# A change to a kernel

A Trainium2 kernel in Tile for eight cores. Each change is traced through the code before it is run; then its result is given, and at the end why.

## The inputs

From the reference program:

~~~python
D_MODEL = 1024
BATCH = 1
SEQ = 512
DEPTH = 2
HEAD_DIM = 64
N_HEADS = D_MODEL // HEAD_DIM
N_MIXERS = 2
N_RWKV = (DEPTH + 1) // 2
N_FOX = DEPTH // 2
RWKV_DECAY_LORA = 64
RWKV_AAA_LORA = 64
RWKV_GATE_LORA = 128
GN_EPS = 64e-5
Q_BLOCK = 128
N_EXPERTS = 16
N_GROUPS = 4
EXPERTS_PER_GROUP = N_EXPERTS // N_GROUPS
TOP_K = 2
D_EXPERT = 512
EXPERT_BLOCK = 128
LN_EPS = 1e-5
ALPHA = (2 * DEPTH) ** 0.25
BETA = (8 * DEPTH) ** -0.25
kernel_name = "hybrid_rwkv7_fox_sharedrouter_moe_deepnorm"
_drawn_inputs = setup_float32
def setup_float32(seed: int = 0) -> dict:
    key = jax.random.key(0)
    ks = jax.random.split(key, 32)
    D, H, N, L_A, L_B = D_MODEL, N_HEADS, HEAD_DIM, N_RWKV, N_FOX
    nrm = lambda i, shape, sc: jax.random.normal(ks[i], shape, jnp.float32) * sc
    unif = lambda i, shape: jax.random.uniform(ks[i], shape, jnp.float32)
    inv = D ** -0.5
    v_cols = jnp.concatenate([jnp.ones((2 * D,)), jnp.full((D,), BETA), jnp.ones((H,))]).astype(jnp.float32)
    return {
        "x": nrm(0, (BATCH, SEQ, D), 1.0),
        "rw_mix": unif(1, (L_A, 6, D)),
        "rw_wr": nrm(2, (L_A, D, D), inv),
        "rw_wk": nrm(3, (L_A, D, D), inv),
        "rw_wv": nrm(4, (L_A, D, D), inv * BETA),
        "rw_wo": nrm(5, (L_A, D, D), inv * BETA),
        "rw_w0": -6.0 + 5.0 * unif(6, (L_A, D)),
        "rw_w1": nrm(7, (L_A, D, RWKV_DECAY_LORA), inv),
        "rw_w2": nrm(8, (L_A, RWKV_DECAY_LORA, D), 0.1 * RWKV_DECAY_LORA ** -0.5),
        "rw_a0": nrm(9, (L_A, D), 0.1),
        "rw_a1": nrm(10, (L_A, D, RWKV_AAA_LORA), inv),
        "rw_a2": nrm(11, (L_A, RWKV_AAA_LORA, D), 0.1 * RWKV_AAA_LORA ** -0.5),
        "rw_g1": nrm(12, (L_A, D, RWKV_GATE_LORA), inv),
        "rw_g2": nrm(13, (L_A, RWKV_GATE_LORA, D), RWKV_GATE_LORA ** -0.5),
        "rw_kk": 0.85 + nrm(14, (L_A, D), 0.05),
        "rw_ka": 1.0 + nrm(15, (L_A, D), 0.05),
        "rw_rk": nrm(16, (L_A, H, N), 0.1),
        "rw_gn_g": 1.0 + nrm(17, (L_A, D), 0.02),
        "rw_gn_b": nrm(18, (L_A, D), 0.02),
        "fx_w_in": nrm(19, (L_B, D, 3 * D + H), inv) * v_cols,
        "fx_b_f": 3.0 + nrm(20, (L_B, H), 0.5),
        "fx_wo": nrm(21, (L_B, D, D), inv * BETA),
        "router_w": nrm(22, (D, N_EXPERTS), inv),
        "router_bias": nrm(23, (N_EXPERTS,), 0.01),
        "moe_w_gate": nrm(24, (DEPTH, N_EXPERTS, D, D_EXPERT), inv * BETA),
        "moe_w_up": nrm(25, (DEPTH, N_EXPERTS, D, D_EXPERT), inv * BETA),
        "moe_w_down": nrm(26, (DEPTH, N_EXPERTS, D_EXPERT, D), D_EXPERT ** -0.5 * BETA),
        "ln_g": 1.0 + nrm(27, (DEPTH, 2, D), 0.02),
        "ln_b": nrm(28, (DEPTH, 2, D), 0.02),
    }
def setup_float32(seed=0):
    import zlib
    import numpy as np
    out = dict(_drawn_inputs(seed))
    spreads = {}
    factors = {'rw_w1': 8.0,
     'rw_w2': 8.0,
     'rw_a0': 5.776,
     'rw_a1': 6.151,
     'rw_a2': 6.462,
     'rw_kk': 5.909,
     'rw_ka': 5.362,
     'rw_rk': 2.668,
     'rw_gn_g': 71.776,
     'rw_gn_b': 69.248,
     'fx_b_f': 32.328,
     'router_bias': 16.482}
    for name, (base, spread) in spreads.items():
        noise = np.random.default_rng([zlib.crc32(name.encode()), seed]).standard_normal(out[name].shape)
        drawn = base * np.exp(spread * noise) if base else spread * noise
        out[name] = __import__('jax').numpy.asarray(drawn.astype(out[name].dtype))
    for name, factor in factors.items():
        out[name] = (out[name] * factor).astype(out[name].dtype)
    return out
def setup_inputs():
    return {k: jnp.asarray(v).astype(jnp.bfloat16) for k, v in setup_float32(0).items()}
~~~

## The kernel

This version passes the check below. Parts that the changes do not touch are left out, as marked.

~~~python
import math
from contextlib import ExitStack
import numpy as np
import ml_dtypes
from concourse import mybir
import concourse.bass as bass
from concourse.kernels.custom_comms.mesh import tile_mesh_allgather_device, tile_mesh_alltoall_device
DBG = {}
DBGON = False
BF = mybir.dt.bfloat16
F32 = mybir.dt.float32
ALU = mybir.AluOpType
ACT = mybir.ActivationFunctionType
AX = mybir.AxisListType
G8 = [list(range(8))]
ALL8 = ("core_a", "core_b", "hbm")
ALPHA = math.sqrt(2.0)
KAPPA = math.exp(-0.5)
LN_EPS = 1e-5
GN_EPS = 64e-5
def input_shard_spec():
    return {
# ... lines 23 to 41 left out
    def add(name, a):
        nonlocal pos
        cols[name] = (pos, pos + a.shape[1])
        pos += a.shape[1]
        parts.append(a.astype(np.float32))
# ... lines 47 to 55 left out
        ev = np.array([j for j in range(128) if (j // b) % 2 == 0])
# ... lines 57 to 69 left out
def _eye():
    return np.concatenate([np.eye(128), np.stack([np.arange(128) < 64, np.arange(128) >= 64], 1) * 1.0, np.tile(np.arange(8)[None, :] > 0, (128, 1)) * 1.0], 1).astype(ml_dtypes.bfloat16)
def _consts32():
    i = np.arange(128)
    pair = ((i[:, None] % 64) == (i[None, :] % 64)) * 0.5
    triu = (i[:, None] <= i[None, :]) * 1.0
    ones = np.ones((128, 128))
    return np.concatenate([pair, triu, ones], 1).astype(np.float32)
def kernel(tc, ins, outs):
    nc = tc.nc
    V, S, P, T, SP = nc.vector, nc.scalar, nc.gpsimd, nc.tensor, nc.sync
    out = outs[0]
    mm = T.matmul
    with tc.sbuf_pool(name="w", bufs=1) as wp, ExitStack() as es:
        def sb(shape, dt, name):
            return wp.tile(shape, dt, name=name)
# ... lines 86 to 89 left out
        def sr(shape, dt, name):
            return rp.tile(shape, dt, name=name)
        def ps(shape, dt=F32, name="ps", tag="ps"):
            return pools[-1].tile(shape, dt, name=name, tag=tag, bufs=2 if tag == "fl" else None)
        def dbg(name, tile_, shape, dt):
            if not DBGON:
                return
            d = nc.dram_tensor("dbg_" + name, list(shape), dt)
            SP.dma_start(out=d[tuple(slice(None) for _ in shape)], in_=tile_[:])
            DBG["dbg_" + name] = 1
# ... lines 100 to 104 left out
        C = sb([128, cnp.shape[1]], BF, "C")
        C32 = sb([128, 384], F32, "C32")
        E0 = sb([128, 138], BF, "E0")
        def c_(name):
            a, b = cc[name]
            return C[:, a:b]
# ... lines 111 to 115 left out
        S.dma_start(out=xo_n[:], in_=ins["x"][0, bass.ds(pid_a * 64, 64), :])
        S.dma_start(out=xp_n[:], in_=ins["x"][0, bass.ds((pid_a * 64 + 511) & 511, 1), :])
# ... lines 118 to 130 left out
        def wload(t, n):
            SP.dma_start(out=t[:], in_=ins[n][0].rearrange("(p k) n -> p k n", p=128))
# ... lines 133 to 142 left out
        ET_ = mybir.EngineType
# ... lines 144 to 152 left out
        gneps = sr([128, 1], F32, "gneps")
# ... lines 154 to 166 left out
        V.tensor_copy(out=flag[:], in_=E0[:, bass.ds(pid_v + 130, 1)])
        eyeh = sr([128, 64], BF, "eyeh")
        V.tensor_copy(out=eyeh[0:64, :], in_=eye[0:64, 0:64])
        V.tensor_copy(out=eyeh[64:128, :], in_=eye[64:128, 64:128])
        def n4(t):
            return t.rearrange("p (n t) -> p n t", n=4)
        def b4(ap):
            return ap.unsqueeze(1).broadcast_to([128, 4, 128])
        def warm(n):
            pw = ps([128, 512], F32, "warm", "fl")
            for _ in range(n):
                mm(pw[:], lhsT=eye, rhs=zl[2, 0][:].rearrange("p n t -> p (n t)"), start=True, stop=True)
        def mixed(wt, j, n, name, eng):
            w_b = sr([128, 8, n], BF, name)
            eng.tensor_tensor(out=w_b[:], in0=wt[:], in1=mix[:, j, :].unsqueeze(2).broadcast_to([128, 8, n]), op=ALU.mult)
            return w_b
# ... lines 183 to 187 left out
        def zl_fill(bs):
            for b in bs:
                for h in range(2):
                    P.tensor_copy(out=zl[b, h][:], in_=b4(eye))
# ... lines 192 to 196 left out
        V.tensor_copy(out=xown[:], in_=pt[:])
        xa = sr([128, 8, 8, 64], BF, "xa")
        def scaled_b(wt, j, name, how):
            w_b = sr([128, 8, 128], BF, name + "b")
            how.tensor_tensor(out=w_b[:], in0=wt[:], in1=mix[:, j, :].unsqueeze(2).broadcast_to([128, 8, 128]), op=ALU.mult)
            return w_b
        def scaled_a(wt, w_b, name, eng):
            w_a = sr([128, 8, 128], BF, name + "a")
            eng.tensor_tensor(out=w_a[:], in0=wt[:], in1=w_b[:], op=ALU.subtract)
            return w_a, w_b
# ... lines 207 to 214 left out
        V.tensor_tensor(out=xx[:, :, 1:64], in0=xown[:, :, 0:63], in1=xown[:, :, 1:64], op=ALU.subtract)
        V.scalar_tensor_tensor(out=xx[:, :, 0], in0=pt1[:, :, 0], scalar=flag[:], in1=xown[:, :, 0], op0=ALU.mult, op1=ALU.subtract)
# ... lines 217 to 231 left out
        S.activation(out=lo_m[0:64, 0, :], in_=pl[0:64, :], func=ACT.Tanh)
        S.copy(out=lo_m[64:128, 0, :], in_=pl[64:128, :])
        S.activation(out=lo_t[:], in_=pl2[:], func=ACT.Tanh, scale=0.5)
        wkb = scaled_b(wk, 2, "swk", V)
        V.tensor_scalar(out=lo_m[:, 1, :], in0=lo_t[:], scalar1=0.5, scalar2=0.5, op0=ALU.mult, op1=ALU.add)
# ... lines 237 to 261 left out
        def load_moe(l, es=(0, 1)):
            for e in es:
                i = 2 * l + e
                for t, n in ((wg, "moe_w_gate"), (wu, "moe_w_up"), (wd, "moe_w_down")):
                    src = ins[n][l, bass.ds(pid_sp + 8 * e, 1)].rearrange("o (k p) n -> p (o k) n", p=128)
                    if t is wd:
                        for g in range(4):
                            c0 = 512 * (g % 2) + 256 * (g // 2)
                            src = ins[n][l, bass.ds(pid_sp + 8 * e, 1), :, c0 : c0 + 256].rearrange("o (k p) n -> p (o k) n", p=128)
                            SP.dma_start(out=t[i][:, :, 256 * g : 256 * g + 256], in_=src)
                        continue
                    SP.dma_start(out=t[i][:], in_=src)
# ... lines 274 to 278 left out
        gT = sb([128, 2, 2, 8], BF, "gT")
# ... lines 280 to 282 left out
        rw = sb([128, 8, 16], BF, "rw")
# ... lines 284 to 296 left out
        pf = sr([128, 12], F32, "pf")
        V.tensor_scalar(out=pf[:, 0:2], in0=pk[:, 0:2], scalar1=0.5, scalar2=None, op0=ALU.mult)
        V.tensor_copy(out=pf[:, 2:3], in_=pk[:, 2:3])
        V.tensor_scalar(out=pf[:, 3:4], in0=pk[:, 3:4], scalar1=0.5, scalar2=None, op0=ALU.mult)
        V.tensor_scalar(out=pf[:, 4:5], in0=pk[:, 3:4], scalar1=-0.5, scalar2=1.0, op0=ALU.mult, op1=ALU.add)
        wr_ = scaled_a(wr, scaled_b(wr, 0, "swr", V), "swr", V)
        def proj(wts, name):
            p_ = ps([128, 512], F32, name, "fl")
            todo = []
            def one(k):
                mm(p_[:], lhsT=wts[0][:, k, :], rhs=xa[:, :, k, :], start=k == 0, stop=False, skip_group_check=True)
            def two(k):
                mm(p_[:, 1:449].rearrange("p (r t) -> p r t", t=64), lhsT=wts[1][:, k, :], rhs=xa[:, 0:7, k, :], start=False, stop=False, skip_group_check=True)
                mm(p_[:, 449:512], lhsT=wts[1][:, k, :], rhs=xa[:, 7, k, 0:63], start=False, stop=k == 7, skip_group_check=True)
            todo = [(one, k) for k in range(8)] + [(two, k) for k in range(8)]
            def go(n):
                for _ in range(min(n, len(todo))):
                    f, k = todo.pop(0)
                    f(k)
            return p_, go
        kps, kgo = proj(wk_, "kps")
        kgo(8)
# ... lines 319 to 323 left out
        thw = sr([128, 512], F32, "thw")
        S.activation(out=thw[:], in_=wps[:].rearrange("p r t -> p (r t)"), func=ACT.Tanh, bias=pf[:, 0:1], scale=0.5)
        tha = sr([128, 512], BF, "tha")
        S.activation(out=tha[:], in_=aps[:].rearrange("p r t -> p (r t)"), func=ACT.Tanh, bias=pf[:, 1:2], scale=0.5)
        V.tensor_scalar(out=sg[:, :, 1:129], in0=thw[:].rearrange("p (n t) -> p n t", n=4), scalar1=0.5, scalar2=0.5, op0=ALU.mult, op1=ALU.add)
        cum = sr([128, 4, 129], F32, "cum")
        V.tensor_tensor_scan(out=cum[:].rearrange("p n t -> p (n t)"), data0=rst[:].rearrange("p n t -> p (n t)"), data1=sg[:].rearrange("p n t -> p (n t)"), initial=0.0, op0=ALU.mult, op1=ALU.add)
        cm = sr([128, 4, 129], F32, "cm")
        V.tensor_tensor(out=cm[:], in0=cum[:], in1=cum[:, :, 64:65].broadcast_to([128, 4, 129]), op=ALU.subtract)
        kkr = sr([128, 4, 128], BF, "kkr")
        S.activation(out=kkr[:], in_=n4(kps[:]), func=ACT.Copy, scale=pf[:, 2:3])
        Pe = sr([128, 4, 129], BF, "Pe")
        S.activation(out=Pe[:], in_=cm[:], func=ACT.Exp, scale=-KAPPA)
        Pi = sr([128, 4, 128], BF, "Pi")
        S.activation(out=Pi[:], in_=cm[:, :, 1:129], func=ACT.Exp, scale=KAPPA)
        pm = sr([128, 4], F32, "pm")
        pl_ = sr([128, 4], F32, "pl_")
        dsc = sr([128, 3], F32, "dsc")
        S.activation(out=pm[:], in_=cum[:, :, 64], func=ACT.Exp, scale=-KAPPA)
        S.activation(out=pl_[:], in_=cm[:, :, 128], func=ACT.Exp, scale=-KAPPA)
        S.preload_act_table_set("natural_log_exp_and_others")
        kkf = kkr[:].rearrange("p n t -> p (n t)")
        sq = sr([128, 512], BF, "sq")
        V.tensor_tensor(out=sq[:], in0=kkf, in1=kkf, op=ALU.mult)
        aa = sr([128, 512], BF, "aa")
        V.tensor_scalar(out=aa[:], in0=tha[:], scalar1=0.5, scalar2=0.5, op0=ALU.mult, op1=ALU.add)
        V.tensor_tensor(out=aa[:], in0=aa[:], in1=kkf, op=ALU.mult)
        rps, rgo = proj(wr_, "rps")
        rgo(4)
        def tpose(src, tag="ps", ns=range(4)):
            pt = ps([128, 4, 128], BF, "pt", tag)
            for n in ns:
                T.transpose(out=pt[:, n, :], in_=src[:, n, :], identity=eye)
            return pt
        pkt = tpose(kkr)
        ssp = ps([128, 4, 2], F32, "ssp")
# ... lines 360 to 362 left out
        V.tensor_scalar(out=r2[:], in0=ssp[:], scalar1=1e-24, scalar2=None, op0=ALU.max)
        V.reciprocal(out=r2[:], in_=r2[:])
        kkn = sr([128, 4, 2, 64], BF, "kkn")
        V.tensor_tensor(out=kkn[:], in0=pkt[:].rearrange("p n (h j) -> p n h j", h=2), in1=r2[:].unsqueeze(3).broadcast_to([128, 4, 2, 64]), op=ALU.mult)
        rgo(4)
        bT = sr([128, 4, 128], BF, "bT")
        V.tensor_tensor(out=bT[:], in0=n4(aa[:]), in1=Pi[:], op=ALU.mult)
# ... lines 370 to 372 left out
        KR = sr([128, 4, 2, 128], BF, "KR")
        V.tensor_tensor(out=KR[:, :, 0, :], in0=pkn[:], in1=Pe[:, :, 0:128], op=ALU.mult)
        rgo(3)
        t1 = sr([128, 512], BF, "t1")
        V.tensor_scalar(out=t1[:], in0=tha[:], scalar1=pf[:, 3:4], scalar2=pf[:, 4:5], op0=ALU.mult, op1=ALU.add)
        NIT, X, XT, p1s = [], [], [], []
        for h in range(2):
            hs = slice(64 * h, 64 * h + 64)
# ... lines 381 to 385 left out
        rsb = sr([128, 512], BF, "rsb")
        S.copy(out=rsb[:], in_=rps[:])
        for h in range(2):
            nit = sr([128, 4, 128], BF, "nit%d" % h)
# ... lines 390 to 392 left out
            V.tensor_tensor(out=xt[:], in0=nit[:], in1=b4(c_("xup")), op=ALU.mult)
            NIT.append(nit), XT.append(xt)
            if h == 0:
                kmod = sr([128, 512], BF, "kmod")
# ... lines 397 to 400 left out
        P.tensor_tensor(out=rkm[:], in0=rsb[:], in1=kmod[:], op=ALU.mult)
        V.tensor_tensor(out=KR[:, :, 1, :], in0=n4(rsb[:]), in1=Pe[:, :, 1:129], op=ALU.mult)
        vps, vgo = proj(wv_, "vps")
        vgo(5)
        for h in range(2):
            px = tpose(XT[h])
            x_ = sr([128, 4, 128], BF, "x%d" % h)
            S.copy(out=x_[:], in_=px[:])
            X.append(x_)
            if h == 0:
# ... lines 411 to 413 left out
        def v_ev():
            S.copy(out=vTs[:], in_=n4(vps[:]))
        def cent():
            p_ = ps([128, 4, 128], F32, "pvc", "fl")
            for n in range(4):
                mm(p_[:, n, :], lhsT=vTs[:, n, :], rhs=c_("cent"), start=True, stop=True)
            held["cent"] = p_
        def cent_ev():
            S.copy(out=vc[:], in_=held["cent"][:])
        MK = sr([128, 4, 2, 128], BF, "MK")
        GB = [[sr([128, 2, 2, 128], BF, "GB%d%d" % (h, half)) for half in range(2)] for h in range(2)]
        QT = [sr([128, 4, 128], BF, "QT%d" % h) for h in range(2)]
        btok = sr([128, 4, 128], BF, "btok")
        ktok = sr([128, 4, 128], BF, "ktok")
        blk = sr([128, 128], BF, "blk")
        P.tensor_copy(out=pf[:, 5:7], in_=pk[:, 5:7])
        P.tensor_scalar(out=blk[:], in0=c_("ones64"), scalar1=pk[:, 4:5], scalar2=None, op0=ALU.mult)
        P.tensor_tensor(out=dsc[:], in0=pl_[:, 0:3], in1=pm[:, 1:4], op=ALU.mult)
        gT_ = sr([128, 512], BF, "gT_")
        GT = sr([128, 512], BF, "GT")
        bonT = sr([128, 512], BF, "bonT")
        AT_ = sr([128, 512], BF, "AT_")
        yp = pools[0].tile([128, 2, 8, 64], F32, name="yp", tag="yp", bufs=1)
        held = {}
        def gram_b(h, half):
            hs = slice(64 * h, 64 * h + 64)
            p1 = ps([128, 2, 256], F32, "p1", "fl")
            for q in range(2):
                n = 2 * half + q
                mm(p1[:, q, :], lhsT=kT[hs, n, :], rhs=KR[hs, n].rearrange("p a t -> p (a t)"), start=True, stop=True)
            held["b", h, half] = p1
        def gram_b_ev(h, half, dve=False):
            p_ = held["b", h, half]
            o, m_ = GB[h][half][:].rearrange("p n a t -> p n (a t)"), c_("mask2").unsqueeze(1).broadcast_to([128, 2, 256])
            raw = sr([128, 2, 256], BF, "rawb%d%d" % (h, half))
            S.copy(out=raw[:], in_=p_[:])
            (V if dve else P).tensor_tensor(out=o, in0=raw[:], in1=m_, op=ALU.mult)
        def gram_q(h):
            hs = slice(64 * h, 64 * h + 64)
            p1 = ps([128, 4, 128], F32, "p1", "fl")
            for n in range(4):
                mm(p1[:, n, :], lhsT=bT[hs, n, :], rhs=KR[hs, n, 1, :], start=True, stop=True)
            held["q", h] = p1
        def gram_q_ev(h):
            raw = sr([128, 4, 128], BF, "rawq%d" % h)
            S.copy(out=raw[:], in_=held["q", h][:])
            P.tensor_tensor(out=QT[h][:], in0=raw[:], in1=b4(c_("upi")), op=ALU.mult)
        def tp(name, src, ns):
            held[name] = tpose(src, "fl" if name != "k" else "ps", ns)
        def tp_ev(name, dst):
            S.copy(out=dst[:, 0:3], in_=held[name][:, 0:3])
        def mv():
            p_ = ps([128, 4, 2, 64], F32, "mvp", "fl")
            for n in range(4):
                for h in range(2):
                    mm(p_[:, n, h, :], lhsT=GB[h][n // 2][:, n % 2, 0, :], rhs=vc[:, n, 64 * h : 64 * h + 64], start=True, stop=True)
            held["mv"] = p_
        def mv_ev():
            S.copy(out=MK[:, :, :, 0:64], in_=held["mv"][:])
        def k2_ev():
            S.copy(out=MK[:, 1:4, :, 64:128], in_=held["k2"][:, 1:4].rearrange("p n (h j) -> p n h j", h=2))
        def y_first(h):
            mm(yp[:, h, 0:4, :], lhsT=zero[:], rhs=vc[:, 0:2, :].rearrange("p n (a i) -> p (n a) i", a=2), start=True, stop=True, skip_group_check=True)
            for n in range(4):
                mm(yp[:, h, n, :], lhsT=GB[h][n // 2][:, n % 2, 1, :], rhs=vc[:, n, 64 * h : 64 * h + 64], start=False, stop=True, skip_group_check=True)
        def gate():
            p_ = ps([128, 8, 64], F32, "pg", "fl")
            mm(p_[:], lhsT=g2[:], rhs=lo_a[:, :, 1, :], start=True, stop=True)
            held["gate"] = p_
        def gate_ev():
            S.copy(out=gT_[:], in_=held["gate"][:].rearrange("p r t -> p (r t)"))
            S.mul(out=GT[:], in_=held["gate"][:].rearrange("p r t -> p (r t)"), mul=pf[:, 5:6])
        def bonus():
            p_ = ps([128, 512], F32, "pbo")
            mm(p_[:], lhsT=blk[:], rhs=rkm[:], start=True, stop=True)
            held["bon"] = p_
        def bonus_ev():
            V.tensor_tensor(out=bonT[:], in0=held["bon"][:], in1=vTs[:].rearrange("p n t -> p (n t)"), op=ALU.mult)
        def bonus_gate():
            P.tensor_scalar(out=bonT[:], in0=bonT[:], scalar1=pf[:, 6:7], scalar2=None, op0=ALU.add)
            P.tensor_tensor(out=AT_[:], in0=bonT[:], in1=gT_[:], op=ALU.mult)
        def c_first():
            p_ = ps([128, 3, 64], F32, "pcs", "fl")
            mm(p_[:], lhsT=zero[:], rhs=vc[:, 0:3, 0:64], start=True, stop=True, skip_group_check=True)
            for h in range(2):
                hs = slice(64 * h, 64 * h + 64)
                for n in range(3):
                    mm(p_[hs, n, :], lhsT=ktok[:, n, hs], rhs=vc[:, n, hs], start=False, stop=True, skip_group_check=True)
            held["pcs"] = p_
        def nothing():
            pass
        tk, tb, tt_ = (lambda: tp("k2", KR[:, :, 0, :], (1, 2, 3))), (lambda: tp("b", bT, (0, 1, 2))), (lambda: tp("k", kT, (0, 1, 2)))
        fill = {
            2: ([lambda: vgo(2)], [], [], [lambda: vgo(1), tb]),
            4: ([lambda: vgo(2)], [lambda: tp_ev("b", btok)], [], [lambda: vgo(1), tk]),
            8: ([lambda: vgo(2)], [k2_ev], [], [lambda: vgo(99), lambda: gram_b(0, 0), v_ev, lambda: gram_b_ev(0, 0)]),
            16: ([lambda: gram_b(0, 1)], [], [], [lambda: gram_b_ev(0, 1, True), cent, tt_]),
            32: ([lambda: gram_b(1, 0)], [cent_ev], [], [lambda: gram_b_ev(1, 0), lambda: gram_b(1, 1), lambda: tp_ev("k", ktok), lambda: gram_q(0)]),
            64: ([lambda: gram_q(1), bonus], [lambda: gram_b_ev(1, 1, True), lambda: gram_q_ev(0), lambda: gram_q_ev(1), mv], [], [mv_ev, bonus_ev]),
        }
        for b in (2, 4, 8, 16, 32, 64):
            def ev(t, par):
                return t[:].rearrange("p m (c two b) -> p m c two b", two=2, b=b)[:, :, :, par, :]
            def cb_(t):
                return t[:].rearrange("p m (c b) -> p m c b", b=b)
            lv = c_("lv%d" % b).rearrange("p (c b) -> p c b", b=b).unsqueeze(1).broadcast_to([128, 4, 64 // b, b])
            pzs = []
            for h in range(2):
                pz = ps([128, 4, 64], F32, "pz")
                for m in range(4):
                    mm(pz[:, m, :], lhsT=NIT[h][:, m, :], rhs=ev(X[h], 0)[:, m], start=True, stop=True)
                pzs.append(pz)
            for h in range(2):
                V.tensor_tensor(out=ev(zl[b, h], 0), in0=cb_(pzs[h]), in1=lv, op=ALU.mult)
            for f in fill[b][0]:
                f()
            for h in range(2):
                Z = zl[b, h]
                if b < 64:
                    px = ps([128, 4, 64], F32, "px")
                    for m in range(4):
                        mm(px[:, m, :], lhsT=XT[h][:, m, :], rhs=ev(Z, 0)[:, m], start=True, stop=True)
                py = ps([128, 4, 64], F32, "py")
                for m in range(4):
                    mm(py[:, m, :], lhsT=Z[:, m, :], rhs=ev(XT[h], 1)[:, m], start=True, stop=True)
                for f in fill[b][1 + h]:
                    f()
                if b < 64:
                    S.copy(out=ev(X[h], 0), in_=cb_(px))
                (S.copy if b == 64 and h else V.tensor_copy)(out=ev(XT[h], 1), in_=cb_(py))
            for f in fill[b][3]:
                f()
        gw = sb([128, 2, 2, 8, 16], BF, "gw")
        cw = sb([128, 2, 2, 16], F32, "cw")
        P.tensor_tensor(out=gw[:].rearrange("p a b k n -> p (a b) k n"), in0=rw[:].unsqueeze(1).broadcast_to([128, 4, 8, 16]), in1=gT[:].rearrange("p a b k -> p (a b) k").unsqueeze(3).broadcast_to([128, 4, 8, 16]), op=ALU.mult)
        NW = []
        for h in range(2):
            pw = ps([128, 4, 128], F32, "pw")
            for n in range(4):
                mm(pw[:, n, 0 : 128 if n else 64], lhsT=XT[h][:, n, :], rhs=MK[:, n, h, 0 : 128 if n else 64], start=True, stop=True)
            (y_first(0), y_first(1), c_first()) if h else None
            nw = sr([128, 4, 128], BF, "nw%d" % h)
            if h:
                S.mul(out=nw[:, 0, 0:64], in_=pw[:, 0, 0:64], mul=-1.0)
                S.mul(out=nw[:, 1:4], in_=pw[:, 1:4], mul=-1.0)
            else:
                V.tensor_scalar(out=nw[:, 0, 0:64], in0=pw[:, 0, 0:64], scalar1=-1.0, scalar2=None, op0=ALU.mult)
                V.tensor_scalar(out=nw[:, 1:4], in0=pw[:, 1:4], scalar1=-1.0, scalar2=None, op0=ALU.mult)
            NW.append(nw)
        pcs = held["pcs"]
        pa = ps([128, 2, 64], F32, "pa")
        pe = ps([128, 4, 128], F32, "pe")
        for h in range(2):
            hs = slice(64 * h, 64 * h + 64)
            for n in range(3):
                mm(pcs[hs, n, :], lhsT=btok[:, n, hs], rhs=NW[h][:, n, 0:64], start=False, stop=True, skip_group_check=True)
            for n in (1, 2):
                mm(pa[hs, n - 1, :], lhsT=NW[h][:, n, 64:128], rhs=btok[:, n, hs], start=True, stop=True)
        for h in range(2):
            hs = slice(64 * h, 64 * h + 64)
            for n in range(1, 4):
                mm(pe[hs, n, :], lhsT=NW[h][:, n, 64:128], rhs=QT[h][:, n, :], start=True, stop=True)
        gate()
        gate_ev()
        for h in range(2):
            for n in range(4):
                mm(yp[:, h, n, :], lhsT=QT[h][:, n, :], rhs=NW[h][:, n, 0:64], start=False, stop=True, skip_group_check=True)
        Cs = sr([128, 3, 64], F32, "Cs")
        ST = sr([128, 3, 64], BF, "ST")
        V.tensor_scalar(out=ST[:, 0, :], in0=pcs[:, 0, :], scalar1=dsc[:, 0:1], scalar2=None, op0=ALU.mult)
        AT = sr([128, 2, 64], BF, "AT")
        V.tensor_tensor(out=AT[:], in0=pa[:], in1=eyeh[:].unsqueeze(1).broadcast_to([128, 2, 64]), op=ALU.add)
        V.tensor_tensor(out=Cs[:, 1:3], in0=pcs[:, 1:3], in1=dsc[:, 1:3].unsqueeze(2).broadcast_to([128, 2, 64]), op=ALU.mult)
        ET = sr([128, 4, 128], BF, "ET")
        def et(a, b):
            V.tensor_tensor(out=ET[:, a:b], in0=pe[:, a:b], in1=KR[:, a:b, 1, :], op=ALU.add)
        def state(n):
            pst = ps([128, 64], F32, "pst")
            for h in range(2):
                hs = slice(64 * h, 64 * h + 64)
                mm(pst[hs, :], lhsT=AT[hs, n - 1, :], rhs=ST[hs, n - 1, :], start=True, stop=True, skip_group_check=True)
            V.scalar_tensor_tensor(out=ST[:, n, :], in0=pst[:], scalar=dsc[:, n : n + 1], in1=Cs[:, n, :], op0=ALU.mult, op1=ALU.add)
        def y_last(n):
            for h in range(2):
                hs = slice(64 * h, 64 * h + 64)
                mm(yp[:, h, n, :], lhsT=ET[hs, n, :], rhs=ST[hs, n - 1, :], start=False, stop=True, skip_group_check=True)
        ysend = sr([128, 8, 64], BF, "ysend")
        ss = [sr([128, 2, 2], F32, "ss%d" % p) for p in range(2)]
        yt = [sr([128, 2, 2, 64], BF, "yt%d" % p) for p in range(2)]
        def y_stats(p):
            y = yp[:, :, 2 * p : 2 * p + 2, :].rearrange("p h n i -> p n h i")
            ysq = sr([128, 2, 2, 64], F32, "ysq%d" % p)
            S.activation(out=ysq[:], in_=y, func=ACT.Square)
            V.tensor_reduce(out=ss[p][:], in_=ysq[:], axis=AX.X, op=ALU.add)
        def y_rstd(p):
            S.activation(out=ss[p][:], in_=ss[p][:], func=ACT.Ln, scale=1.0 / 64, bias=gneps[:])
            S.activation(out=ss[p][:], in_=ss[p][:], func=ACT.Exp, scale=-0.5)
        def y_out(p):
            y = yp[:, :, 2 * p : 2 * p + 2, :].rearrange("p h n i -> p n h i")
            V.tensor_tensor(out=yt[p][:], in0=y, in1=ss[p][:].unsqueeze(3).broadcast_to([128, 2, 2, 64]), op=ALU.mult)
            held["y", p] = ps([128, 256], BF, "pt")
            for q in range(2):
                T.transpose(out=held["y", p][:, 128 * q : 128 * q + 128], in_=yt[p][:, q].rearrange("p h i -> p (h i)"), identity=eye)
        def y_send(p):
            ys = ysend[:, 4 * p : 4 * p + 4, :].rearrange("p s t -> p (s t)")
            V.tensor_tensor(out=ys, in0=held["y", p][:], in1=GT[:, 256 * p : 256 * p + 256], op=ALU.mult)
            V.tensor_tensor(out=ys, in0=ys, in1=AT_[:, 256 * p : 256 * p + 256], op=ALU.add)
        bonus_gate()
        state(1)
        et(1, 2)
        y_last(1)
        state(2)
        et(2, 4)
        y_stats(0)
        y_last(2)
        y_last(3)
        y_rstd(0)
        y_stats(1)
        y_rstd(1)
        pw = ps([128, 2, 2, 16], F32, "pw")
        for a in range(2):
            for l in range(2):
                for k in range(8):
                    mm(pw[:, a, l, :], lhsT=c_("ones"), rhs=gw[:, a, l, k, :], start=k == 0, stop=k == 7)
        warm(2)
        y_out(0)
        warm(1)
        y_out(1)
        y_send(0)
        y_send(1)
        warm(4)
        S.copy(out=cw[:], in_=pw[:])
        S.preload_act_table_set("silu_and_others")
        yrecv = sb([128, 8, 64], BF, "yrecv")
        tile_mesh_alltoall_device(tc, yrecv[:], ysend[:], replica_groups=G8)
        tick2 = sb([128, 8], BF, "tick2")
        SP.dma_start(out=tick2[:], in_=yrecv[:, 7, 0:8])
        wqk = sb([128, 8, 384], BF, "wqk")
        wff = sb([128, 8, 16], BF, "wff")
        for j in range(3):
            SP.dma_start(out=wqk[:, :, 128 * j : 128 * j + 128], in_=ins["fx_w_in"][0, :, bass.ds(pid_sp * 128 + 1024 * j, 128)].rearrange("(k p) n -> p k n", p=128))
        SP.dma_start(out=wff[:], in_=ins["fx_w_in"][0, :, 3072:3088].rearrange("(k p) n -> p k n", p=128))
        bfb = sb([128, 16], BF, "bfb")
        SP.dma_start(out=bfb[:], in_=ins["fx_b_f"][0:1, :].broadcast_to([128, 16]))
        ms_cm.__exit__(None, None, None)
        pp_cm.__exit__(None, None, None)
        pools.append(es.enter_context(tc.psum_pool(name="ps", bufs=8)))
        zpp = []
        for pc in range(2):
            zp = ps([128, 256], F32, "zp")
            for k in range(8):
                for h in range(2):
                    c0 = 512 * h + 256 * pc
                    mm(zp[64 * h : 64 * h + 64, :], lhsT=yrecv[:, k, :], rhs=wo[:, k, c0 : c0 + 256], start=k == 0, stop=k == 7, skip_group_check=True)
            zpp.append(zp)
        rp_cm.__exit__(None, None, None)
        lp = es.enter_context(tc.sbuf_pool(name="l", bufs=1))
        t2 = es.enter_context(tc.sbuf_pool(name="t2", bufs=2))
        def sl_(shape, dt, name):
            return lp.tile(shape, dt, name=name)
# ... lines 674 to 680 left out
        V.tensor_scalar(out=rb5[:], in0=rb[:], scalar1=0.5, scalar2=None, op0=ALU.add)
        PB = sl_([128, 4, 64], BF, "PB")
# ... lines 683 to 686 left out
        def warm2(n):
            pw = ps([128, 512], F32, "warm")
            for _ in range(n):
                mm(pw[:], lhsT=eye, rhs=lnp[:, 0, 0, :], start=True, stop=True)
        def wo_stage(recv, w_):
            zps = []
            for pc in range(2):
                zp = ps([128, 256], F32, "zp")
                for k in range(8):
                    for h in range(2):
                        c0 = 512 * h + 256 * pc
                        mm(zp[64 * h : 64 * h + 64, :], lhsT=recv[:, k, :], rhs=w_[:, k, c0 : c0 + 256], start=k == 0, stop=k == 7, skip_group_check=True)
                zps.append(zp)
            return zps
        def to_T(src, dst, pc, strided=False):
            pt = ps([128, 2, 128], BF, "pt")
            for jj in range(2):
                j = 2 * pc + jj
                T.transpose(out=pt[:, jj, :], in_=src[:, 256 * pc + jj : 256 * pc + 256 : 2] if strided else src[:, 128 * j : 128 * j + 128], identity=eye)
            S.copy(out=dst[:].rearrange("p (h j) t -> p j h t", h=2)[:, 2 * pc : 2 * pc + 2], in_=pt[:].rearrange("p j (h t) -> p j h t", h=2))
        def layer_norm(zps, res, ln, route=False, last=False):
            z = t2.tile([128, 512], F32, name="z")
            s6 = t2.tile([128, 2, 6], F32, name="s6")
            zT = t2.tile([128, 8, 64], BF, name="zT", bufs=1)
            zb = t2.tile([128, 512], BF, name="zb", bufs=1)
            for pc in range(2):
# ... lines 713 to 715 left out
                if route:
                    S.copy(out=zb[:, cs], in_=z[:, cs])
                    to_T(zb, zT, pc, True)
            m2 = t2.tile([128, 3], F32, name="m2")
# ... lines 720 to 722 left out
            pst_ = ps([128, 3], F32, "pst_")
            mm(pst_[:], lhsT=C32[:, 256:384], rhs=epsc[:], start=True, stop=False)
            mm(pst_[:], lhsT=C32[:, 0:128], rhs=m2[:], start=False, stop=True)
            mu = pst_
            vr = t2.tile([128, 2], F32, name="vr")
# ... lines 728 to 730 left out
            if route:
                l = ln // 2
                pr = ps([128, 16], F32, "pr")
                for k in (0, 1, 4, 5, 2, 3, 6, 7):
                    for c in range(2):
                        mm(pr[64 * c : 64 * c + 64, :], lhsT=zT[:, k, :], rhs=gw[:, 0, l, k, :], start=k == 0, stop=k == 7, skip_group_check=True)
                logits = t2.tile([128, 16], F32, name="logits")
            hn = z
            V.scalar_tensor_tensor(out=hn[:], in0=z[:], scalar=mu[:, 0:1], in1=lnp[:, 0, ln, :], op0=ALU.subtract, op1=ALU.mult)
            hb = t2.tile([128, 512], BF, name="hb")
            if route:
                V.scalar_tensor_tensor(out=logits[:], in0=cw[:, 0, l, :], scalar=mu[:, 0:1], in1=pr[:], op0=ALU.mult, op1=ALU.subtract, reverse1=True)
            for cs in (slice(0, 256), slice(256, 512)) if last else (slice(0, 512),):
                V.scalar_tensor_tensor(out=hb[:, cs], in0=hn[:, cs], scalar=vr[:, 0:1], in1=lnp[:, 1, ln, cs], op0=ALU.mult, op1=ALU.add)
            if route:
                V.scalar_tensor_tensor(out=logits[:], in0=logits[:], scalar=vr[:, 0:1], in1=cw[:, 1, l, :], op0=ALU.mult, op1=ALU.add)
            if last:
                return hb
            def residual():
                hf = t2.tile([128, 512], F32, name="hf")
                V.scalar_tensor_tensor(out=hf[:], in0=hn[:], scalar=vr[:, 0:1], in1=lnp[:, 1, ln, :], op0=ALU.mult, op1=ALU.add)
                return hf
            return hb, residual, logits
        def route(logits):
            th = t2.tile([128, 16], F32, name="rth")
            S.activation(out=th[:], in_=logits[:], func=ACT.Tanh, scale=0.5)
            sel = t2.tile([128, 4, 4], F32, name="sel")
            V.scalar_tensor_tensor(out=sel[:].rearrange("p a b -> p (a b)"), in0=th[:], scalar=0.5, in1=rb5[:], op0=ALU.mult, op1=ALU.add)
            hi = t2.tile([128, 4, 2], F32, name="hi")
            lo = t2.tile([128, 4, 2], F32, name="lo")
            V.tensor_tensor(out=hi[:], in0=sel[:, :, 0:2], in1=sel[:, :, 2:4], op=ALU.max)
            V.tensor_tensor(out=lo[:], in0=sel[:, :, 0:2], in1=sel[:, :, 2:4], op=ALU.min)
            m_ = t2.tile([128, 4, 4], F32, name="m_")
            V.tensor_tensor(out=m_[:, 0, :], in0=hi[:, :, 0], in1=hi[:, :, 1], op=ALU.max)
            V.tensor_tensor(out=m_[:, 1, :], in0=hi[:, :, 0], in1=hi[:, :, 1], op=ALU.min)
            V.tensor_tensor(out=m_[:, 2, :], in0=lo[:, :, 0], in1=lo[:, :, 1], op=ALU.max)
            V.tensor_tensor(out=m_[:, 1, :], in0=m_[:, 1, :], in1=m_[:, 2, :], op=ALU.max)
            V.tensor_tensor(out=m_[:, 3, :], in0=m_[:, 0, :], in1=m_[:, 1, :], op=ALU.add)
            gm = t2.tile([128, 1], F32, name="gm")
            V.tensor_reduce(out=gm[:], in_=m_[:, 3, :], axis=AX.X, op=ALU.max)
            gs = t2.tile([128, 4], F32, name="gs")
            V.tensor_scalar(out=gs[:], in0=m_[:, 3, :], scalar1=gm[:], scalar2=None, op0=ALU.is_ge)
            V.tensor_tensor(out=sel[:], in0=sel[:], in1=m_[:, 1, :].unsqueeze(2).broadcast_to([128, 4, 4]), op=ALU.is_ge)
            mk = t2.tile([128, 16], BF, name="mk")
# ... lines 775 to 780 left out
            pay = t2.tile([128, 8, 3], BF, name="pay")
            S.copy(out=pay[:, :, 1:3].rearrange("p c e -> p e c"), in_=pc[:, 1, :].rearrange("p (e c) -> p e c", e=2))
            js = t2.tile([128, 16], F32, name="js")
            V.tensor_tensor(out=js[:], in0=pc[:, 0, :], in1=mk[:], op=ALU.mult)
            V.tensor_tensor(out=pay[:, :, 0], in0=js[:, 0:8], in1=js[:, 8:16], op=ALU.add)
            def gates():
                sg_ = t2.tile([128, 16], F32, name="sg_")
                V.scalar_tensor_tensor(out=sg_[:], in0=th[:], scalar=1.0, in1=mk[:], op0=ALU.add, op1=ALU.mult, accum_out=gm[:])
                V.reciprocal(out=gm[:], in_=gm[:])
                ge = t2.tile([128, 8], BF, name="ge")
                V.tensor_tensor(out=sg_[:, 0:8], in0=sg_[:, 0:8], in1=sg_[:, 8:16], op=ALU.add)
                V.tensor_scalar(out=ge[:], in0=sg_[:, 0:8], scalar1=gm[:], scalar2=None, op0=ALU.mult)
                return ge
            return pay, gates
        def moe(l, ln, zps, res, after):
# ... lines 796 to 798 left out
            ga = t2.tile([128, 8, 24], BF, name="ga")
            with tc.collective(replica_groups=G8, shared_outs=[hall[:], ga[:]], sems=2) as cc_:
# ... lines 801 to 803 left out
                own = t2.tile([64, 4, 8, 16], BF, name="own", tag="gb", bufs=1)
# ... lines 805 to 810 left out
            go = t2.tile([128, 8, 3], BF, name="go")
            V.tensor_copy(out=go[:], in_=ga[:, :, bass.ds(pid_v * 3, 3)])
            Pm = t2.tile([128, 8, 64], BF, name="Pm", bufs=1)
            wi = t2.tile([1, 2], F32, name="wi")
            wint = t2.tile([1, 4], mybir.dt.int32, name="wint")
            def pm_half(a):
                V.tensor_tensor(out=Pm[:, 4 * a : 4 * a + 4], in0=iota.unsqueeze(1).broadcast_to([128, 4, 64]), in1=go[:, 4 * a : 4 * a + 4, 0:1].broadcast_to([128, 4, 64]), op=ALU.is_equal)
# ... lines 818 to 839 left out
            def dyn(ap, e):
                return (ap[:, :, ::-1] if e else ap).shape_from_register(srs[e])
            banks = [(ps([128, 8, 64], F32, "p_g%d" % q), ps([128, 8, 64], F32, "p_u%d" % q)) for q in range(2)]
            for e in range(2):
                i = 2 * l + e
                def hid_mm(j, g, k):
                    p_, w_ = banks[j % 2][g], (wu if g else wg)[i]
                    lhsT = w_[:, k, 128 * j : 128 * j + 128]
                    if k == 0 and e == 0 and j < 2:
                        mm(p_[:], lhsT=lhsT, rhs=xs[:, 0], start=True, stop=True)
                    else:
                        mm(dyn(p_[:], e), lhsT=lhsT, rhs=dyn(xs[:, k], e), start=k == 0, stop=True, skip_group_check=True)
# ... lines 852 to 861 left out
                for j in range(4):
# ... lines 863 to 867 left out
                    sl = t2.tile([128, 512], BF, name="sl")
# ... lines 869 to 914 left out
        def prefetch(ga):
            tick = sl_([64, 16], BF, "tick")
            SP.dma_start(out=tick[:], in_=ga[0:64, 7, 0:16])
            load_moe(1)
# ... lines 919 to 943 left out
        P.tensor_copy(out=tri32[:, 0, :], in_=c_("tri64"))
        P.tensor_copy(out=tri32[:, 1, :], in_=c_("ones64"))
# ... lines 946 to 957 left out
        V.tensor_tensor(out=uf[:], in0=pf_[:], in1=bfb[:], op=ALU.add)
        V.scalar_tensor_tensor(out=ua[:], in0=uf[:], scalar=-1.0, in1=uf[:], op0=ALU.mult, op1=ALU.max)
        S.activation(out=ua[:], in_=ua[:], func=ACT.Exp, scale=-1.0)
        S.activation(out=ua[:], in_=ua[:], func=ACT.Ln, bias=1.0)
        V.scalar_tensor_tensor(out=nl[:], in0=uf[:], scalar=0.0, in1=ua[:], op0=ALU.min, op1=ALU.subtract, reverse1=True)
# ... lines 963 to 966 left out
        V.tensor_copy(out=ncs[:].rearrange("p s j h -> p j s h"), in_=pcs[:].rearrange("p j (s h) -> p j s h", h=2))
# ... lines 968 to 973 left out
        def fl(ap):
            return ap.rearrange("p r t -> p (r t)")
        def qkv_mm(p_, j, ks):
            for k in ks:
                mm(p_[:], lhsT=wqk[:, k, 128 * j : 128 * j + 128], rhs=hTa[:, :, k, :], start=k == 0, stop=k == 7)
# ... lines 979 to 984 left out
        V.tensor_tensor(out=tot[:, 0, 2:9], in0=nlr[:, 1:8, 1, :], in1=nlr[:, 0:7, 1, :], op=ALU.add)
        V.tensor_copy(out=tot[:, 0, 1:2], in_=nlr[:, 0:1, 1, :])
        V.tensor_tensor(out=tot[:, 1, 3:9], in0=tot[:, 0, 3:9], in1=tot[:, 0, 1:7], op=ALU.add)
        V.tensor_copy(out=tot[:, 1, 1:3], in_=tot[:, 0, 1:3])
        V.tensor_tensor(out=tot[:, 2, 5:9], in0=tot[:, 1, 5:9], in1=tot[:, 1, 1:5], op=ALU.add)
        V.tensor_copy(out=tot[:, 2, 1:5], in_=tot[:, 1, 1:5])
# ... lines 991 to 993 left out
        V.tensor_copy(out=c3[:, :, 0::64], in_=clr)
        V.tensor_tensor(out=cr[:], in0=clr, in1=c3[:, :, 0::64], op=ALU.subtract)
        V.tensor_copy(out=c3[:, :, 1::64], in_=cr[:])
        V.tensor_tensor(out=c3[:, :, 2::64], in0=cr[:], in1=c3[:, :, 1::64], op=ALU.subtract)
# ... lines 998 to 1002 left out
        S.copy(out=kh[0][0:64, :], in_=fl(pk[0:64]))
        S.copy(out=kh[1][64:128, :], in_=fl(pk[64:128]))
        V.tensor_copy(out=kh[0][64:128, :], in_=fl(pct[64:128]))
        V.tensor_copy(out=kh[1][0:64, :], in_=fl(pct[0:64]))
# ... lines 1007 to 1012 left out
        def s_alloc(i):
            L = 128 * (i + 1)
            for h in range(2 if i > 1 else 1):
                sp_ = ps([128, 2, 256], F32, "sp_")
                sps[i, h] = fl(sp_[:])[:, 0:L] if i > 1 else sp_[:, :, 0:L]
        def s_mm(i):
            L = 128 * (i + 1)
            for h in range(2):
                o = sps[i, h] if i > 1 else sps[i, 0][:, h, :]
                mm(o, lhsT=qh[h][:, 128 * i : 128 * i + 128], rhs=kh[h][:, 0:L], start=True, stop=True, skip_group_check=True)
                mm(o[:, L - 128 : L], lhsT=eye, rhs=c_("neg"), start=False, stop=True, skip_group_check=True)
        def s_max(i, h):
            V.tensor_reduce(out=mxp[:, i, 96 - 64 * h : 97 - 64 * h] if i > 1 else mxp[:, i, 32::64][:, ::-1], in_=sps[i, h], axis=AX.X, op=ALU.max)
        def m_T(i):
            pms[i] = ps([128, 128], BF, "pm")
            T.transpose(out=pms[i][:], in_=mxp[:, i, :], identity=eye)
        def m_row(i, h):
            b = 96 - 64 * h
            S.copy(out=qh[h][b : b + 1, 128 * i : 128 * i + 128], in_=pms[i][b : b + 1, :])
        def st_mm(i):
            for h in range(2):
                st = ps([128, 4, 128], F32, "st")
                sts[i, h] = st
            for h in range(2):
                st = sts[i, h]
                for n in range(i + 1):
                    mm(st[:, n, :], lhsT=kh[h][:, 128 * n : 128 * n + 128], rhs=qh[h][:, 128 * i : 128 * i + 128], start=n == 0, stop=True, skip_group_check=True)
                mm(st[:, i, :], lhsT=eye, rhs=c_("negT"), start=False, stop=True, skip_group_check=True)
        def st_exp(i, hh=(0, 1)):
            for h in hh:
                p_ = sl_([128, i + 1, 128], BF, "pT%d%d" % (i, h))
                S.activation(out=p_[:, 0 : i + 1, :], in_=sts[i, h][:, 0 : i + 1, :], func=ACT.Exp)
                pTs[i, h] = p_
        def o_mm(i):
            if i % 2:
                pos[i] = ps([128, 2, 2, 65], F32, "po_")
            po_ = pos[i | 1]
            for h in range(2):
                for n in range(i + 1):
                    mm(po_[:, i % 2, h, :], lhsT=pTs[i, h][:, n, :], rhs=va[:, n, h, :], start=n == 0, stop=n == i)
        def o_scale(i):
            rd = t2.tile([128, 2, 2], F32, name="rd")
            V.reciprocal(out=rd[:], in_=pos[i][:, :, :, 64])
            on = sl_([128, 2, 2, 64], BF, "on%d" % i)
            V.tensor_tensor(out=on[:], in0=pos[i][:, :, :, 0:64], in1=rd[:].unsqueeze(3).broadcast_to([128, 2, 2, 64]), op=ALU.mult)
            pos[i] = on
        def o_T(i):
            pt = ps([128, 2, 128], BF, "pt")
            for a in range(2):
                T.transpose(out=pt[:, a, :], in_=pos[i][:, a].rearrange("p h v -> p (h v)"), identity=eye)
            S.copy(out=osend[:, 2 * i - 2 : 2 * i + 2, :], in_=pt[:].rearrange("p a (s t) -> p (a s) t", s=2))
# ... lines 1064 to 1084 left out
        V.tensor_copy(out=vT[:], in_=fl(pv[:]))
# ... lines 1086 to 1103 left out
        V.tensor_copy(out=va[:, :, :, 0:64], in_=pvt[:].rearrange("p n (h v) -> p n h v", h=2))
# ... lines 1105 to 1137 left out
~~~

## The check

Each version is built for the chip and then run in the instruction-level simulator with its race detector on. The run must end, and the outputs must be finite and agree with the reference within bounds. A version can fail by a data race, a semaphore race, a deadlock, NaN or inf, wrong values, a read of memory that it has not written, or a refusal by the build. The simulator fills memory that was never written with NaN and refuses most reads of bytes that still belong to an earlier tile. Tile gives a tile its slot at its first write; tiles of one tag take their slots in the order in which the code first writes them, while other ready work may be reordered; a deadlock over slots is found when the kernel is built.

## Change 1, to the kernel above

~~~diff
--- before.py
+++ after.py
@@ -447,6 +447,9 @@
             o, m_ = GB[h][half][:].rearrange("p n a t -> p n (a t)"), c_("mask2").unsqueeze(1).broadcast_to([128, 2, 256])
             raw = sr([128, 2, 256], BF, "rawb%d%d" % (h, half))
             S.copy(out=raw[:], in_=p_[:])
+            if (h, half) == (1, 1):
+                held["gb11"] = lambda: V.tensor_tensor(out=o, in0=raw[:], in1=m_, op=ALU.mult)
+                return
             (V if dve else P).tensor_tensor(out=o, in0=raw[:], in1=m_, op=ALU.mult)
         def gram_q(h):
             hs = slice(64 * h, 64 * h + 64)
@@ -508,8 +511,8 @@
             4: ([lambda: vgo(2)], [lambda: tp_ev("b", btok)], [], [lambda: vgo(1), tk]),
             8: ([lambda: vgo(2)], [k2_ev], [], [lambda: vgo(99), lambda: gram_b(0, 0), v_ev, lambda: gram_b_ev(0, 0)]),
             16: ([lambda: gram_b(0, 1)], [], [], [lambda: gram_b_ev(0, 1, True), cent, tt_]),
-            32: ([lambda: gram_b(1, 0)], [cent_ev], [], [lambda: gram_b_ev(1, 0), lambda: gram_b(1, 1), lambda: tp_ev("k", ktok), lambda: gram_q(0)]),
-            64: ([lambda: gram_q(1), bonus], [lambda: gram_b_ev(1, 1, True), lambda: gram_q_ev(0), lambda: gram_q_ev(1), mv], [], [mv_ev, bonus_ev]),
+            32: ([lambda: gram_b(1, 0)], [cent_ev, lambda: gram_b_ev(1, 0)], [], [lambda: gram_b(1, 1), lambda: tp_ev("k", ktok), lambda: gram_b_ev(1, 1, True), lambda: gram_q(0), lambda: gram_q_ev(0)]),
+            64: ([lambda: gram_q(1), mv], [lambda: gram_q_ev(1), mv_ev], [], [gate, bonus, lambda: S.copy(out=gT_[:], in_=held["gate"][:].rearrange("p r t -> p (r t)")), lambda: warm(1)]),
         }
         for b in (2, 4, 8, 16, 32, 64):
             def ev(t, par):
@@ -540,12 +543,10 @@
                     f()
                 if b < 64:
                     S.copy(out=ev(X[h], 0), in_=cb_(px))
-                (S.copy if b == 64 and h else V.tensor_copy)(out=ev(XT[h], 1), in_=cb_(py))
+                V.tensor_copy(out=ev(XT[h], 1), in_=cb_(py))
             for f in fill[b][3]:
                 f()
-        gw = sb([128, 2, 2, 8, 16], BF, "gw")
-        cw = sb([128, 2, 2, 16], F32, "cw")
-        P.tensor_tensor(out=gw[:].rearrange("p a b k n -> p (a b) k n"), in0=rw[:].unsqueeze(1).broadcast_to([128, 4, 8, 16]), in1=gT[:].rearrange("p a b k -> p (a b) k").unsqueeze(3).broadcast_to([128, 4, 8, 16]), op=ALU.mult)
+        held["gb11"]()
         NW = []
         for h in range(2):
             pw = ps([128, 4, 128], F32, "pw")
@@ -560,6 +561,12 @@
                 V.tensor_scalar(out=nw[:, 0, 0:64], in0=pw[:, 0, 0:64], scalar1=-1.0, scalar2=None, op0=ALU.mult)
                 V.tensor_scalar(out=nw[:, 1:4], in0=pw[:, 1:4], scalar1=-1.0, scalar2=None, op0=ALU.mult)
             NW.append(nw)
+        bonus_ev()
+        S.mul(out=GT[:], in_=held["gate"][:].rearrange("p r t -> p (r t)"), mul=pf[:, 5:6])
+        bonus_gate()
+        gw = sb([128, 2, 2, 8, 16], BF, "gw")
+        cw = sb([128, 2, 2, 16], F32, "cw")
+        P.tensor_tensor(out=gw[:].rearrange("p a b k n -> p (a b) k n"), in0=rw[:].unsqueeze(1).broadcast_to([128, 4, 8, 16]), in1=gT[:].rearrange("p a b k -> p (a b) k").unsqueeze(3).broadcast_to([128, 4, 8, 16]), op=ALU.mult)
         pcs = held["pcs"]
         pa = ps([128, 2, 64], F32, "pa")
         pe = ps([128, 4, 128], F32, "pe")
@@ -573,11 +580,6 @@
             hs = slice(64 * h, 64 * h + 64)
             for n in range(1, 4):
                 mm(pe[hs, n, :], lhsT=NW[h][:, n, 64:128], rhs=QT[h][:, n, :], start=True, stop=True)
-        gate()
-        gate_ev()
-        for h in range(2):
-            for n in range(4):
-                mm(yp[:, h, n, :], lhsT=QT[h][:, n, :], rhs=NW[h][:, n, 0:64], start=False, stop=True, skip_group_check=True)
         Cs = sr([128, 3, 64], F32, "Cs")
         ST = sr([128, 3, 64], BF, "ST")
         V.tensor_scalar(out=ST[:, 0, :], in0=pcs[:, 0, :], scalar1=dsc[:, 0:1], scalar2=None, op0=ALU.mult)
@@ -618,17 +620,24 @@
             ys = ysend[:, 4 * p : 4 * p + 4, :].rearrange("p s t -> p (s t)")
             V.tensor_tensor(out=ys, in0=held["y", p][:], in1=GT[:, 256 * p : 256 * p + 256], op=ALU.mult)
             V.tensor_tensor(out=ys, in0=ys, in1=AT_[:, 256 * p : 256 * p + 256], op=ALU.add)
-        bonus_gate()
+        def y_mid(h):
+            for n in range(4):
+                mm(yp[:, h, n, :], lhsT=QT[h][:, n, :], rhs=NW[h][:, n, 0:64], start=False, stop=True, skip_group_check=True)
+        y_mid(0)
         state(1)
+        y_mid(1)
         et(1, 2)
+        warm(1)
         y_last(1)
         state(2)
+        warm(1)
         et(2, 4)
         y_stats(0)
         y_last(2)
         y_last(3)
-        y_rstd(0)
+        S.activation(out=ss[0][:], in_=ss[0][:], func=ACT.Ln, scale=1.0 / 64, bias=gneps[:])
         y_stats(1)
+        S.activation(out=ss[0][:], in_=ss[0][:], func=ACT.Exp, scale=-0.5)
         y_rstd(1)
         pw = ps([128, 2, 2, 16], F32, "pw")
         for a in range(2):
~~~

### Trace

1. The diff in order.
   - `gram_b_ev`: for (1, 1) the copy into `raw` stays, and the masked multiply into `GB[1][1]` becomes a lambda in `held["gb11"]`.
   - `fill[32]`: `gram_b_ev(1, 0)` moves to slot 1. `gram_b_ev(1, 1, True)` and `gram_q_ev(0)` move to slot 3 (tag "fl").
   - `fill[64]`: `gram_q(1)`, `mv` in slot 0; `gram_q_ev(1)`, `mv_ev` in slot 1; `gate`, `bonus`, the `gT_` copy and `warm(1)` in slot 3.
   - The last `XT` copy for b = 64, h = 1 moves from ScalarE to VectorE.
   - `held["gb11"]()` is called after the level loop; `gw` and `cw` move below the `NW` loop.
   - After the `NW` loop: `bonus_ev`, the `GT` multiply, `bonus_gate`.
   - The old `gate()`, `gate_ev()` and `yp` middle loop are removed. The latter returns as `y_mid(h)`, between the `state` steps, with `warm(1)` calls.
   - `y_rstd(0)` is split around `y_stats(1)`.

2. PSUM tag "fl", which has `bufs=2`. First writes from b = 16 on are: b01, cent, b10, b11, q0, q1, mv, gate, warm, pcs. For b10, evacuation now follows `cent_ev`; both readers come before b11 is written. For b11, the ScalarE copy into `raw` is traced before `gram_q(0)`, so that bank is released by the copy and not by the deferred multiply. For q0, `gram_q_ev(0)` is traced before `gram_q(1)`. Does gate pin its bank too long? Its last reader is the `GT` multiply, traced after `c_first`. Warm has no reader, so its bank is free once its matmul ends, and pcs can take it. Even if pcs waited for gate's bank, the `GT` multiply needs only the gate matmul and `pf`, neither of which depends on pcs. No cycle appears in this tag.

3. PSUM tag "ps". The new long-lived tile is `pbo`, written by `bonus` in `fill[64][3]` and read by `bonus_ev` after the `NW` loop. Between them come `pw` for h = 0 and for h = 1, each read by the `nw` multiplies. `yp` is 2·8·64 fp32 = 4 KiB, which is two banks; "fl" takes two, which leaves up to four for "ps". The default count is in left-out lines. `pbo` plus two `pw` tiles fit four banks, and `pa`, `pe` are first written after `bonus_ev`. Nothing here waits on something that comes later.

4. Who writes what the moved calls read? The trips of the deferred multiply deserve a list.
   - `gram_b_ev(0, 0)` and `gram_b_ev(0, 1, True)` multiply into `GB[0][0]` and `GB[0][1]` at once, at b = 8 and b = 16.
   - `gram_b_ev(1, 0)` multiplies into `GB[1][0]` at b = 32, slot 1.
   - `gram_b_ev(1, 1, True)` at b = 32, slot 3, writes only `raw`, stores the lambda and returns. `GB[1][1]` is not written.
   - `held["gb11"]()` stands after `for b in (2, 4, 8, 16, 32, 64)` has ended, so it is traced after all of `fill[64]`.

5. Question: does anything in `fill[64]` read `GB[1][1]`? Slot 0 calls `mv`, whose loop is `for n in range(4): for h in range(2): mm(p_[:, n, h, :], lhsT=GB[h][n // 2][:, n % 2, 0, :], ...)`. First trips: n = 0 reads `GB[0][0]`, then `GB[1][0]`; both are written. n = 1 reads the same two tiles. At n = 2, h = 0 it reads `GB[0][1]`, written. At n = 2, h = 1 the index is `GB[1][1][:, 0, 0, :]`. The last trip, n = 3, h = 1, reads `GB[1][1][:, 1, 0, :]`. Those two reads precede the only writer in trace order.

6. Can another line close that? `GB` is created by `sr([128, 2, 2, 128], BF, "GB%d%d")`, one distinct name per (h, half), and that call writes nothing. The printed lines hold no memset of `GB` and no other write than the `out=o` multiply; the left-out ranges that come before the `GB` definition cannot write it, and none lies between the definition and the level loop. Reordering does not help either: dependencies follow traced accesses, so the later multiply becomes a write after the read, held behind `mv`. In the old order, `gram_b_ev(1, 1, True)` stood before `mv` in the same fill list and its multiply was immediate; the new arrangement loses that edge. `GB[1][1]` has no slot or contents at `mv`, since the slot comes at first write.

7. Consequence. The stationary operand at n = 2, h = 1 is unwritten SBUF, either NaN-filled or bytes that belonged to another tile. `mv_ev` copies `p_` into `MK`, `NW` multiplies it, and the result would reach `yp`. The illegal read itself comes first.

8. Remaining places. `y_first(1)` reads `GB[1][1][:, q, 1, :]` after `held["gb11"]()`, so that reader is in order. `QT[0]` and `QT[1]` are written on GpSimd before `pe` and `y_mid`. `bonus_gate` reads `bonT` and `gT_`, both written earlier. `bonus_gate` uses SBUF operands only, legal for GpSimd. `gw` is still written before the later `pw` matmuls.

9. `y_mid(0)` and `y_mid(1)` go to `yp` before every `y_last`. They accumulate with `start=False` on columns opened by `y_first`, one bank per h, and `y_first`'s zero matmul has set the bits of the first four rows. The `ss[0]` split keeps Ln before Exp, both before `y_out(0)`. The last `XT` copy now on VectorE moves PSUM to SBUF in a legal way.

10. Weighing: only one fault is found, and it holds on every schedule. `mv` reads `GB[1][1]` at n = 2 and 3 before any instruction writes it. NaN values downstream would come later than the read. The forecast is a failure by a read of never-written memory.

Verdict before the run: it reads memory that it has not written, or goes out of bounds (chance of passing: 3 in 100).

### Result

The version read memory that it had not written, or went out of bounds.

~~~text
concourse.bass_interp.WorkerFailure: Worker process crashed during simulation: 1 (exit code 1), 2 (exit code 1), 3 (exit code 1), 4 (exit code 1), 5 (exit code 1), 6 (exit code 1), 7 (exit code 1), 8 (exit code 1)
Worker 1 raised RuntimeError: Attempt to read data for sbuf tensor GB11_519 (id: 105) accessed memory that's uninitialized
(The other workers' errors are in this exception's `raised`, and on stderr.)
~~~

## Trying a fix

Step 5 found it: `GB11_519` (id 105) in Worker 1's message is `GB[1][1]`, which `mv` reads at n = 2 and 3 with h = 1. The deferred multiply must precede `mv`, so `held["gb11"]()` moves into `fill[64]` slot 0, between `gram_q(1)` and `mv`.

~~~diff
--- before.py
+++ after.py
@@ -513,5 +513,5 @@
             16: ([lambda: gram_b(0, 1)], [], [], [lambda: gram_b_ev(0, 1, True), cent, tt_]),
             32: ([lambda: gram_b(1, 0)], [cent_ev, lambda: gram_b_ev(1, 0)], [], [lambda: gram_b(1, 1), lambda: tp_ev("k", ktok), lambda: gram_b_ev(1, 1, True), lambda: gram_q(0), lambda: gram_q_ev(0)]),
-            64: ([lambda: gram_q(1), mv], [lambda: gram_q_ev(1), mv_ev], [], [gate, bonus, lambda: S.copy(out=gT_[:], in_=held["gate"][:].rearrange("p r t -> p (r t)")), lambda: warm(1)]),
+            64: ([lambda: gram_q(1), lambda: held["gb11"](), mv], [lambda: gram_q_ev(1), mv_ev], [], [gate, bonus, lambda: S.copy(out=gT_[:], in_=held["gate"][:].rearrange("p r t -> p (r t)")), lambda: warm(1)]),
         }
         for b in (2, 4, 8, 16, 32, 64):
@@ -547,5 +547,4 @@
             for f in fill[b][3]:
                 f()
-        held["gb11"]()
         NW = []
         for h in range(2):
~~~

The multiply fills all of `GB[1][1]` from `raw`, copied at b = 32, before `mv` and `y_first(1)` read it. It stays deferred on VectorE and takes no new tile or PSUM bank. What it waits on, the earlier ScalarE copy among it, is traced before `mv`, so no cycle arises. What remains is a second fault hidden behind the first, such as a slot cycle around `pbo` or the gate bank; the printed counts, two banks for "fl" and likely four for "ps", show none. Chance of passing: 90 in 100.

The patched version passed the check.

The run confirms that the multiply ahead of `mv` cures the fault, and the check finds no second fault behind it; the patched version was not run on a chip. The patch adds no more order than `mv` needs. It gives up part of the deferral: the multiply no longer waits until the level loop has ended, and `mv` now waits for it. The count of two banks for "fl" is printed in `ps`; the count of four for "ps" rests on a pool size in left-out lines, as the forecast's "likely" says.

## Why change 1 failed

Tile orders conflicting accesses as the code traces them. That is how the check's dependencies are built, and it makes a write that is traced after a read wait for that read, so no schedule can fill the tile in time. Before the change, `gram_b_ev(1, 1, True)` stood ahead of `mv` in slot 1 of `fill[64]` and multiplied at once, so the write was traced first.

A chip would be harmed too, by the code: the matmuls would use whatever bytes lay there, `mv_ev` would put the products into `MK`, and `NW` and `yp` would follow. Not run.

The trace in hindsight. The forecast was right. Step 5 decided it, by running the indices of `mv` to the tile that the message names; step 4 had placed the only writer after the loop, and step 6 tested whether an unseen write or a reordering could close the gap.

Step 1 is loose on one point: `y_mid(0)` stands before `state(1)`, and only `y_mid(1)` stands between the `state` steps. Step 2's list of first writes in "fl" stops at pcs, though the later `warm` calls also take that tag.

Step 3's bank count for "ps" rested on a left-out pool size, as it said. The failing version got past the build, where a deadlock over slots is found, so it met none in the tags of steps 2 and 3. The checks in steps 8 and 9 concern mostly code traced after `mv`; the patched version keeps those lines, apart from the place of the `held["gb11"]()` call, and passes.

To carry over. When a change defers a tile's only write into a stored lambda, find where the lambda is called and run the indices of every reader traced before that call, readers inside the same loop's fill lists included.
